# A change to a kernel

A Trainium2 kernel in raw Bass. Each change is traced through the code before it is run; then its result is given, and at the end why.

## The inputs

From the reference program:

~~~python
D_MODEL = 2048
BATCH = 1
SEQ = 256
DEPTH = 2
N_A_LAYERS = DEPTH // 2
N_B_LAYERS = DEPTH - N_A_LAYERS
RWKV_HEAD = 64
RWKV_HEADS = D_MODEL // RWKV_HEAD
D_DECAY_LORA = max(32, int(round(1.8 * D_MODEL ** 0.5 / 32)) * 32)
D_AAA_LORA = max(32, int(round(1.8 * D_MODEL ** 0.5 / 32)) * 32)
D_GATE_LORA = max(32, int(round(0.6 * D_MODEL ** 0.8 / 32)) * 32)
GN_EPS = 64e-5
MOBA_HEAD_DIM = 128
MOBA_HEADS = D_MODEL // MOBA_HEAD_DIM
MOBA_BLOCK = 256
MOBA_TOPK = 3
MOBA_Q_CHUNK = 32
NEG = -1e30
D_FF = ((8 * D_MODEL // 3 + 255) // 256) * 256
ALPHA = (2 * DEPTH) ** 0.25
BETA = (8 * DEPTH) ** -0.25
LN_EPS = 1e-5
kernel_name = "yoco_rwkv7_moba_deepnorm"
_drawn_inputs = setup_inputs
def setup_inputs(seed: int = 0) -> dict:
    key = jax.random.key(seed)
    ks = iter(jax.random.split(key, 40))
    f32 = jnp.float32
    D, F, H, N = D_MODEL, D_FF, RWKV_HEADS, RWKV_HEAD
    A, Bn = N_A_LAYERS, N_B_LAYERS
    HD = MOBA_HEADS * MOBA_HEAD_DIM
    def dense(shape, fan_in, scale=1.0):
        return jax.random.normal(next(ks), shape, f32) * (scale * fan_in ** -0.5)
    def noise(shape, s):
        return jax.random.normal(next(ks), shape, f32) * s
    ratio = jnp.arange(D, dtype=f32) / (D - 1)
    w0_base = -6.0 + 5.0 * ratio ** 0.85 + 0.5
    return {
        "x": jax.random.normal(next(ks), (BATCH, SEQ, D), f32),
        "a_mix": jax.random.uniform(next(ks), (A, 6, D), f32, 0.1, 0.9),
        "a_w_r": dense((A, D, D), D),
        "a_w_k": dense((A, D, D), D),
        "a_w_v": dense((A, D, D), D),
        "a_w_o": dense((A, D, D), D, BETA),
        "a_w0": w0_base[None, :] + noise((A, D), 0.1),
        "a_w1": dense((A, D, D_DECAY_LORA), D, 0.1),
        "a_w2": dense((A, D_DECAY_LORA, D), D_DECAY_LORA, 0.1),
        "a_a0": noise((A, D), 0.1),
        "a_a1": dense((A, D, D_AAA_LORA), D, 0.1),
        "a_a2": dense((A, D_AAA_LORA, D), D_AAA_LORA, 0.1),
        "a_g1": dense((A, D, D_GATE_LORA), D),
        "a_g2": dense((A, D_GATE_LORA, D), D_GATE_LORA),
        "a_k_k": 0.85 + noise((A, D), 0.02),
        "a_k_a": 1.0 + noise((A, D), 0.02),
        "a_r_k": -0.04 + noise((A, H, N), 0.02),
        "a_lnx_w": 1.0 + noise((A, D), 0.02),
        "a_lnx_b": noise((A, D), 0.02),
        "kv_w_k": dense((D, HD), D),
        "kv_w_v": dense((D, HD), D),
        "b_w_q": dense((Bn, D, HD), D),
        "b_w_o": dense((Bn, HD, D), HD, BETA),
        "ffn_w_gate": dense((DEPTH, D, F), D),
        "ffn_w_up": dense((DEPTH, D, F), D),
        "ffn_w_down": dense((DEPTH, F, D), F, BETA),
        "ln1_w": 1.0 + noise((DEPTH, D), 0.02),
        "ln1_b": noise((DEPTH, D), 0.02),
        "ln2_w": 1.0 + noise((DEPTH, D), 0.02),
        "ln2_b": noise((DEPTH, D), 0.02),
    }
def setup_inputs(seed=0):
    import zlib
    import numpy as np
    out = dict(_drawn_inputs(seed))
    spreads = {}
    factors = {'a_w1': 8.0,
     'a_w2': 8.0,
     'a_a0': 5.771,
     'a_a1': 8.0,
     'a_a2': 8.0,
     'a_k_k': 8.0,
     'a_k_a': 8.0,
     'a_r_k': 7.811,
     'a_lnx_w': 8.0,
     'a_lnx_b': 8.0}
    for name, (base, spread) in spreads.items():
        noise = np.random.default_rng([zlib.crc32(name.encode()), seed]).standard_normal(out[name].shape)
        drawn = base * np.exp(spread * noise) if base else spread * noise
        out[name] = __import__('jax').numpy.asarray(drawn.astype(out[name].dtype))
    for name, factor in factors.items():
        out[name] = (out[name] * factor).astype(out[name].dtype)
    return out
~~~

## The kernel

This version passes the check below. Parts that the changes do not touch are left out, as marked.

~~~python
from contextlib import ExitStack
import numpy as np
import concourse.bass as bass
from concourse import mybir
F32 = mybir.dt.float32
F32R = mybir.dt.float32r
ALU = mybir.AluOpType
ACT = mybir.ActivationFunctionType
AX = mybir.AxisListType
P = 128
D = 2048
T = 256
TT = T // P
KT = D // P
NB = 512
NJ = D // NB
FF = 5632
FT = FF // P
FB = FF // NB
KC = 2
RING = 4
PLAIN = 3
SOLID = 2
FK = 4
FU = FK * 2
CJ = KT // KC
CF = FT // KC
# ... lines 28 to 33 left out
EARLY = GROUPS // 2
# ... lines 35 to 88 left out
PH = {}
_c = _j = 0
for _name, _jobs, _per in (("proj", 10, CJ), ("wo", NJ, CJ), ("up0", 2 * FB, CJ), ("down0", NJ, CF), ("kvq", 12, CJ),
                           ("ao", NJ, CJ), ("up1", 2 * FB, CJ), ("down1", NJ, CF)):
    assert _c % RING == 0 and _j % 2 == 0
    PH[_name] = (_c, _j)
    _c += _jobs * _per - (WHOLE if _name == "wo" else 0)
    _j += _jobs
CHUNKS = _c
class Count:
# ... lines 99 to 105 left out
    def enter(self, i, per):
        self.start, self.per = self.n, per
        self.base = i * per + self.start
        self.n = 0
    def leave(self, trips):
        assert self.n == self.per, (self.n, self.per)
        self.base, self.n = 0, self.start + trips * self.per
def trunk(nc, x, rows, rwkv_rows, lora, w, consts, ln_rows, y):
    with ExitStack() as ctx:
        def sem(name):
            return ctx.enter_context(nc.semaphore(name))
        def sb(name, shape, dt=F32, stack=ctx):
            return stack.enter_context(nc.sbuf_tensor(name, shape, dt))
        stats = sb("stats", [P, TT, NJ, 6])
        mv = sb("mv", [P, TT, 2])
        var = sb("var", [P, TT])
        rstd = sb("rstd", [P, TT])
        small = sb("small", [P, 32])
        gsm = sb("gsm", [P, 5, 8])
        nsmall = sb("nsmall", [P, 48])
        idle = sb("idle", [P, 10])
        bsum = sb("bsum", [P, TT, 2 * PAIRS])
        asm = [sb(f"asm{n}", [P, 3, 2, 2]) for n in range(2)]
        pad_ring = sb("pad_ring", [P, 176])
        raw = sb("raw", [P, RING, KC, NB])
        with ExitStack() as early:
            rec2 = sb("rec2", [P, 8192], stack=early)
        whi = sb("whi", [P, RING, KC, NB], F32R)
        wlo = sb("wlo", [P, RING, KC, NB], F32R)
        with ExitStack() as early:
            a2t = sb("a2t", [P, 8192], stack=early)
        ahi = sb("ahi", [P, KT, T], F32R)
        alo = sb("alo", [P, KT, T], F32R)
        ident = sb("ident", [P, P])
        mixT = sb("mixT", [P, 6 * KT])
        lnT = sb("lnT", [P, 2 * 2 * 2 * KT])
# ... lines 142 to 147 stand in the diff
        ps = ctx.enter_context(nc.psum_tensor("ps", [P, 8, NB], F32))
        def carve(base, at, *shape):
            n = int(np.prod(shape))
            v = base[:, at:at + n]
            if len(shape) == 1:
                return v
            names = "abcd"[:len(shape)]
            return v.rearrange(f"p ({' '.join(names)}) -> p {' '.join(names)}", **{q: n for q, n in zip(names[:-1], shape[:-1])})
        KB = 256
        K_ = carve(big, 0, TT, D)
        L_ = carve(big, 16 * KB, TT, D)
        hw = carve(big, 32 * KB, T)
        ha = carve(big, 33 * KB, T)
        hg = carve(big, 34 * KB, 2, T)
        mtmp = carve(big, 36 * KB, 2, KC, T)
        R_ = carve(big, 40 * KB, TT, D)
        KN_ = carve(big, 56 * KB, TT, D)
        A_ = carve(big, 72 * KB, TT, D)
        xT = carve(big, 88 * KB, KT, T + 1)
        V_ = carve(big, 88 * KB, TT, D)
        xxT = carve(big, 104 * KB + KB // 2, KT, T)
        LK = big[:, 16 * KB:96 * KB].rearrange("p (n x) -> p n x", n=2)
        rowsn = carve(big, 121 * KB, P)
        rowsl = carve(big, 122 * KB, P)
        xn = K_
        w1 = carve(big, 56 * KB, KT, LR)
        a1 = carve(big, 62 * KB, KT, LR)
        g1 = carve(big, 40 * KB, KT, LG)
        w2 = carve(big, 0, D)
        a2 = carve(big, 8 * KB, D)
        places = {"a2t": [a2t, 0, 28 * KB], "rec2": [rec2, 0, 8192]}
# ... lines 179 to 184 left out
        masks = carve(big, 121 * KB, C_CAP - C_TI)
# ... lines 186 to 195 left out
        MQ = tmp("a2t", 2, 3, P)
        S = tmp("a2t", 2, 3, CHUNK)
        PC = carve(pad_ring, 0, 3, 2, 4)
        y_sq = carve(big, 32 * KB, TT, 2 * P)
        parb, parw = carve(a2t, 28 * KB, 2, 2 * P), carve(a2t, 30 * KB, 2, 2 * P)
        g2p = [tmp("rec2", 2, 2 * P) for _ in range(3)]
        E = carve(big, 36 * KB, 2, TT, 2 * P)
        BH = (A_, K_)
        rk = carve(big, 32 * KB, NB)
        ntmp = carve(big, 36 * KB, TT, NB)
        zf = carve(big, 104 * KB + KB // 2, WHOLE * KC, T)
        rawf = raw[:].rearrange("p s k n -> p s (k n)").rearrange("p s (k n) -> p s k n", k=FK)
        H = carve(common, 0, TT, D)
        Zn = carve(common, 16 * KB, TT, D)
        hF = carve(a2t, KT * T, KT, T)
# ... lines 211 to 216 stand in the diff
        okept = carve(big, 88 * KB, KEPT, 2, T)
        QKT = [carve(big, (100 + 4 * n) * KB, 2, 4 * P) for n in range(2)]
        Sm = [carve(big, (108 + 3 * n) * KB, 2, 3 * P) for n in range(2)]
        PT = [carve(big, (114 + 3 * n) * KB, 2, 3 * P) for n in range(2)]
        cap = carve(big, 120 * KB, 3 * P)
        raw_landed = [sem(f"raw_landed{s}") for s in range(RING)]
        hi_done, split_done, chunk_used = sem("hi_done"), sem("split_done"), sem("chunk_used")
        bank_free = [sem("bank_free0"), sem("bank_free1")]
# ... lines 225 to 233 left out
        masks_in, h0_in, wb_in, cap_in = (sem(n) for n in ("masks_in", "h0_in", "wb_in", "cap_in"))
# ... lines 235 to 258 left out
        y_out = sem("y_out")
        block = ctx.enter_context(nc.Block())
        @block.sync
        def _(sp):
            def chunk(c, s, src):
                if not isinstance(c, int) or c >= RING:
                    sp.wait_ge(split_done, c - (RING - 1))
                sp.dma_start(raw[:, s], src.rearrange("(k p) n -> p k n", p=P)).then_inc(raw_landed[s], 16)
            def stream(c0, mats, kt, col):
                for n, m in enumerate(mats):
                    for j in range(kt // KC):
                        c = n * (kt // KC) + j
                        chunk(c0 + c, c % RING, m[j * KC * P:(j + 1) * KC * P, col])
            def stream_first(c0, m):
                for ch in range(CJ):
                    if RING <= ch < RING + PLAIN:
                        sp.wait_ge(chunk_used, c0 + ch - RING + 1)
                    chunk(c0 + ch, ch % RING, m[ch * KC * P:(ch + 1) * KC * P, 0:NB])
            def blocks(c0, mats, kt, n, n0=0):
                per = len(mats) * kt // KC
                if per % RING:
                    with sp.Fori(0, n // 2) as i:
                        for b in range(2):
                            for j in range(kt // KC):
                                c = b * (kt // KC) + j
                                chunk(i * (2 * per) + (c0 + c), c % RING,
                                      mats[0][j * KC * P:(j + 1) * KC * P, bass.ds(i * (2 * NB) + (n0 + b) * NB, NB)])
                else:
                    with sp.Fori(0, n) as i:
                        stream(i * per + c0, mats, kt, bass.ds(i * NB + n0 * NB, NB))
            xv = x[0].rearrange("(t p) d -> p t d", p=P)
            for b in range(NJ):
                cs = slice(b * NB, (b + 1) * NB)
                sp.dma_start(xn[:, :, cs], xv[:, :, cs]).then_inc(x_in[b], 16)
            sp.wait_ge(wa1_in[1], 16)
            stream(0, [w["k"]], KT, slice(0, NB))
            for b in range(1, NJ):
                stream(b * CJ, [w["k"]], KT, slice(b * NB, (b + 1) * NB))
            blocks(PH["proj"][0] + NJ * CJ, [w["r"]], KT, NJ)
            blocks(PH["proj"][0] + 2 * NJ * CJ, [w["v"]], KT, SOLID)
            def load_g2(g):
                if g >= 3:
                    sp.wait_ge(gate_made, g - 2)
                sp.dma_start(g2p[g % 3], lora["g2"][:, g * 2 * P:(g + 1) * 2 * P].rearrange("(k p) n -> p k n", p=P)).then_inc(g2_in[g % 3], 16)
            for n in range(LATE * KT // FK):
                if n == RING:
                    sp.wait_ge(chunk_used, PH["wo"][0])
# ... lines 306 to 308 left out
                cs = slice((EARLY + n // (KT // FK)) * 2 * P, (EARLY + n // (KT // FK) + 1) * 2 * P)
                if n < RING:
                    sp.wait_ge(split_done, PH["wo"][0] - RING + n + 1)
                else:
                    sp.wait_ge(fill_used, n - RING + 1)
                sp.dma_start(rawf[:, s], w["v"][ch * FK * P:(ch + 1) * FK * P, cs].rearrange("(k p) n -> p k n", p=P)).then_inc(fill_landed[s], 16)
            for g in range(3, GROUPS):
                load_g2(g)
            for g in range(WHOLE):
                sp.wait_ge(fill_used, LATE * KT // FK - RING + g + 1)
                sp.dma_start(raw[:, g], w["o"][g * KC * P:(g + 1) * KC * P, 0:NB].rearrange("(k p) n -> p k n", p=P)).then_inc(fill_landed[g], 16)
            for e, (b, ch) in enumerate(ZOUT):
                if e < RING:
                    sp.wait_ge(w_used, e + 1)
                chunk(PH["wo"][0] + e, e % RING, w["o"][ch * KC * P:(ch + 1) * KC * P, b * NB:(b + 1) * NB])
            blocks(PH["wo"][0] + len(ZOUT), [w["o"]], KT, NJ - 2, 2)
            stream_first(PH["up0"][0], w["gate"][0])
            stream(PH["up0"][0] + CJ, [w["up"][0]], KT, slice(0, NB))
# ... lines 327 to 332 left out
            for e, (b, ch) in enumerate(OUT):
                chunk(PH["ao"][0] + e, e % RING, w["ao"][ch * KC * P:(ch + 1) * KC * P, b * NB:(b + 1) * NB])
            blocks(PH["ao"][0] + 2 * CJ, [w["ao"]], KT, NJ - 2, 2)
            stream_first(PH["up1"][0], w["gate"][1])
            stream(PH["up1"][0] + CJ, [w["up"][1]], KT, slice(0, NB))
            blocks(PH["up1"][0] + 2 * CJ, [w["gate"][1], w["up"][1]], KT, FB - 1, 1)
            blocks(PH["down1"][0], [w["down"][1]], FT, NJ)
            yv = y[0].rearrange("(t p) d -> p t d", p=P)
            for t in range(TT):
# ... lines 342 to 348 stand in the diff
            xv = x[0].rearrange("(t p) d -> p t d", p=P)
            nc.gpsimd.memset(idle[:], 0.0).then_inc(idle_set, 1)
            pool.wait_ge(idle_set, 1)
            def wait_aside(k, ready, value):
                pool.wait_ge(ready, value)
                nc.gpsimd.tensor_tensor(idle[:, k:k + 1], idle[:, 0:1], idle[:, 0:1], ALU.mult)
            nc.gpsimd.dma_start(ident[:], consts[:, C_ID:C_ID + P]).then_inc(id_in, 16)
            nc.gpsimd.dma_start(rowsn[0:6 * KT], rows).then_inc(rows_in, 16)
# ... lines 357 to 370 left out
            for n in range(NJ):
                if n:
                    pool.wait_ge(nk_done, n)
                nc.gpsimd.dma_start(rk, rwkv_rows[2, n * NB:(n + 1) * NB].partition_broadcast(P)).then_inc(rk_in, 16)
# ... lines 375 to 388 left out
            def naturals(g):
                cs = slice(g * 2 * P, (g + 1) * 2 * P)
                Pi, Pn, Pe = E[:, 0], E[:, 1], L_[:, :, cs]
                pool.wait_ge(decay_done, g + 1)
                then(5, nc.gpsimd.tensor_tensor(Pe, Pe, Pi, ALU.mult))
                nc.gpsimd.tensor_tensor(KN_[:, :, cs], KN_[:, :, cs], Pe, ALU.mult)
                nc.gpsimd.tensor_tensor(R_[:, :, cs], R_[:, :, cs], Pi, ALU.mult)
                for m in BH:
                    last = nc.gpsimd.tensor_tensor(m[:, :, cs], m[:, :, cs], Pn, ALU.mult)
# ... lines 398 to 400 left out
            def bonus(g):
                cs = slice(g * 2 * P, (g + 1) * 2 * P)
                def heads(m):
                    return m[:, :, cs].rearrange("p t (h i) -> p t h i", i=HD)
# ... lines 405 to 408 left out
                nc.gpsimd.tensor_tensor(KN_[:, :, cs], KN_[:, :, cs], across(parb[:, g % 2]), ALU.add).then_inc(bonus_set, 1)
            def finish(g):
                yv, vv, gv = (m[:, :, g * 2 * P:(g + 1) * 2 * P] for m in (R_, KN_, L_))
# ... lines 412 to 414 left out
                then(4, nc.gpsimd.tensor_tensor(yv, yv, across(parw[:, g % 2]), ALU.mult))
                then(5, nc.gpsimd.tensor_tensor(yv, yv, vv, ALU.add))
                nc.gpsimd.tensor_tensor(yv, yv, gv, ALU.mult).then_inc(zz_done, 1)
            naturals(0)
            pool.wait_ge(chunk_used, PH["wo"][0])
# ... lines 420 to 441 left out
            nc.gpsimd.dma_start(H, xv).then_inc(h0_in, 16)
# ... lines 443 to 447 left out
            load_wb(1, chunk_used, PH["kvq"][0])
            nc.gpsimd.dma_start(cap, consts[:, C_CAP:C_END]).then_inc(cap_in, 16)
            load_wb(2, qk_tr, STEPS)
            pool.wait_ge(chunk_used, PH["down1"][0])
            nc.gpsimd.dma_start(wb_last, lnw(3)).then_inc(wb_in, 16)
# ... lines 453 to 455 left out
        def _(pe):
            mm, tr = nc.tensor.matmul, nc.tensor.transpose
            def chunk(c, ch, parity, kt, hi, lo):
                s = (ch + (CF * parity if kt == FT else 0)) % RING
                pe.wait_ge(split_done, c + (ch + 1))
                for k2 in range(KC):
                    k = ch * KC + k2
                    for t in range(TT):
                        o, tok = ps[:, 2 * parity + t, :], slice(t * P, (t + 1) * P)
                        mm(o, hi[:, k, tok], whi[:, s, k2, :], start=(k == 0), stop=False)
                        mm(o, hi[:, k, tok], wlo[:, s, k2, :], start=False, stop=False)
                        last = mm(o, lo[:, k, tok], whi[:, s, k2, :], start=False, stop=(k == kt - 1))
                last.then_inc(chunk_used, 1)
            def job(c, u, parity, kt, hi, lo):
                pe.wait_ge(bank_free[parity], u + 1)
                for ch in range(kt // KC):
# ... lines 472 to 491 stand in the diff
                        last.then_inc(tile_done, 1)
            def last_two(c, j, kt, hi, lo):
                job(c, j // 2, 0, kt, hi, lo)
                last_job(c + kt // KC, j // 2, kt, hi, lo)
            def first_job(c, u, ready, ready0):
                pe.wait_ge(bank_free[0], u + 1)
                for ch in range(CJ):
                    pe.wait_ge(ready, ready0 + ch + 1)
                    chunk(c, ch, 0, KT, ahi, alo)
            def jobs(c0, j0, n, kt, hi, lo):
                per = kt // KC
                with pe.Fori(0, n // 2) as i:
                    for b in range(2):
                        job(i * (2 * per) + (c0 + b * per), i + j0 // 2, b, kt, hi, lo)
# ... lines 506 to 509 left out
            for g in range(KT // KC):
                pe.wait_ge(x_in[g * KC * P // NB], 16)
                if g >= 4:
                    pe.wait_ge(xt_copied, g - 3)
                for k2 in range(KC):
                    for t in range(TT):
                        k = g * KC + k2
                        last = tr(ps[:, 4 + g % 4, k2 * T + t * P:k2 * T + (t + 1) * P], xn[:, t, k * P:(k + 1) * P], ident[:])
                last.then_inc(xt_made, 1)
            pe.wait_ge(xt_copied, KT // KC)
            for n, (m, buf) in enumerate(((w1, L_), (a1, A_))):
                pe.wait_ge(wa1_in[n], 16)
                mx = buf.rearrange("p t (k n) -> p (t k) n", n=T)
                for k in range(KT):
                    pe.wait_ge(lmix_done, n * KT + k + 1)
                    last = mm(ps[0:LR, 4 + n, 0:T], m[:, k, :], mx[:, k, :], start=(k == 0), stop=(k == KT - 1))
# ... lines 526 to 528 left out
            for k in range(KT):
                pe.wait_ge(lmix_done, 2 * KT + k + 1)
                for m in range(2):
                    last = mm(ps[:, 6 + m, 0:T], g1[:, k, m * P:(m + 1) * P], mx[:, k, :], start=(k == 0), stop=(k == KT - 1))
# ... lines 533 to 536 left out
            for n in range(2 * NJ):
# ... lines 538 to 540 left out
                for t in range(TT):
                    last = mm(ps[:, 4 + 2 * (n % 2) + t, :], h[0:LR + 1, t * P:(t + 1) * P],
                              m[0:LR + 1, (n % NJ) * NB:(n % NJ + 1) * NB], start=True, stop=True)
# ... lines 544 to 549 left out
            def decays(g):
                cs = slice(g * 2 * P, (g + 1) * 2 * P)
# ... lines 552 to 554 left out
                mm(ps[:, 4], tri_i, L_[:, :, cs], start=True, stop=True)
# ... lines 556 to 727 left out
            def out_parts(n):
                for _ in range(n):
                    g, k2, t = part[0] // 4, part[0] // 2 % 2, part[0] % 2
# ... lines 731 to 801 left out
            for b in range(2):
                pe.wait_ge(bank_free[b], 6)
# ... lines 804 to 836 left out
            def z_chunk(e):
                b, ch = ZOUT[e]
                if ch == 0:
                    pe.wait_ge(bank_free[b], j // 2 + 1)
                pe.wait_ge(z_tr_done, ZMADE[ch])
                pe.wait_ge(split_done, c + e + 1)
                for k2 in range(KC):
                    k = ch * KC + k2
                    for t in range(TT):
                        o, tok, s = ps[:, 2 * b + t, :], slice(t * P, (t + 1) * P), e % RING
# ... lines 847 to 849 left out
                last.then_inc(chunk_used, 1)
# ... lines 851 to 855 left out
            def normed_job(n, name):
# ... lines 857 to 865 left out
                def plain(t, ch):
                    tok = slice(t * P, (t + 1) * P)
                    pe.wait_ge(ln_aff, (n * TT + t) * NJ + ch // 2 + 1)
                    pe.wait_ge(raw_landed[ch], (c // RING + 1) * 16)
# ... lines 870 to 872 left out
                    if t:
                        last.then_inc(chunk_used, 1)
                for b in range(NJ):
                    turned(0, b)
                pe.wait_ge(bank_free[0], j // 2 + 1)
# ... lines 878 to 888 left out
            def ffn(layer):
                c0, j0 = PH[f"up{layer}"]
                u0 = layer * FB
                def h_transposes(i):
                    pe.wait_ge(bank_free[1], i + (j0 // 2 + 2 - u0))
# ... lines 894 to 905 left out
                pe.wait_ge(bank_free[0], j // 2 + 1)
# ... lines 907 to 919 left out
            def heads_tr(i):
                pe.wait_ge(bank_free[i // 2 % 2], (j + i // 2) // 2 + 2)
# ... lines 922 to 957 left out
            def out_chunk(e):
                b, ch = OUT[e]
                if ch == 0:
                    pe.wait_ge(bank_free[b], PH["ao"][1] // 2 + 1)
                pe.wait_ge(olo_set, ch + 1)
                pe.wait_ge(split_done, PH["ao"][0] + e + 1)
                for k2 in range(KC):
                    k = ch * KC + k2
                    for t in range(TT):
                        o, tok, s = ps[:, 2 * b + t, :], slice(t * P, (t + 1) * P), e % RING
# ... lines 968 to 970 left out
                last.then_inc(chunk_used, 1)
            def linear(p, n):
                b, ch = p // 2 + 1, p % 2 * 4 + n
                if ch == 0:
                    pe.wait_ge(bank_free[b % 2], (j + b) // 2 + 1)
# ... lines 976 to 1007 left out
        def _(act):
            A = nc.scalar.activation
            def split_hi(c, u, n):
                for ch in range(n):
                    s = (c + ch if isinstance(c, int) else ch) % RING
                    act.wait_ge(raw_landed[s], ((c + ch) // RING + 1 if isinstance(c, int) else u + ch // RING + 1) * 16)
                    if not isinstance(c, int) or c + ch >= RING:
                        act.wait_ge(chunk_used, c + (ch - RING + 1))
                    nc.scalar.copy(whi[:, s], raw[:, s]).then_inc(hi_done, 1)
            act.wait_ge(rows_made, 2)
            nc.scalar.copy(mixT[:], ps[:, 0, 0:6 * KT]).then_inc(bank_free[0], 1)
            nc.scalar.copy(lnT[:], ps[:, 2, 0:P]).then_inc(bank_free[1], 1)
            for g in range(KT // KC):
                act.wait_ge(xt_made, g + 1)
                nc.scalar.copy(xT[:, g * KC:(g + 1) * KC, 1:T + 1], ps[:, 4 + g % 4, :].rearrange("p (k t) -> p k t", k=KC)).then_inc(xt_copied, 1)
            split_hi(0, 0, RING)
            def operand_hi(n, g):
                act.wait_ge(mix_done, n * (KT // KC) + g + 1)
                nc.scalar.copy(ahi[:, g * KC:(g + 1) * KC], xxT[:, g * KC:(g + 1) * KC] if n == 2 else mtmp[:, g % 2]).then_inc(mixhi_done, 1)
# ... lines 1027 to 1029 left out
            nc.scalar.copy(ha[0:LR], ps[0:LR, 5, 0:T]).then_inc(lora1_copied, 1)
# ... lines 1031 to 1041 left out
            def project(c0, n, dst, col=0):
                with act.Fori(0, n // 2) as i:
                    for b in range(2):
                        split_hi(i * (2 * CJ) + (c0 + b * CJ + RING), i * (2 * CJ // RING) + (c0 + b * CJ + RING) // RING, CJ)
                        act.wait_ge(chunk_used, i * (2 * CJ) + (c0 + (b + 1) * CJ))
                        nc.scalar.copy(dst[:, :, bass.ds(i * (2 * NB) + (col + b * NB), NB)], ps[:, 2 * b:2 * b + 2, :]).then_inc(bank_free[b], 1)
            def decays(g):
# ... lines 1049 to 1056 left out
                cs = slice(g * 2 * P, (g + 1) * 2 * P)
                A(L_[:, :, cs], L_[:, :, cs], ACT.Exp, scale=DECAY).then_inc(decay_done, 1)
            def evacuate(c0, b, dst):
                act.wait_ge(chunk_used, c0 + (b + 1) * CJ)
                nc.scalar.copy(dst[:, :, b * NB:(b + 1) * NB], ps[:, 2 * (b % 2):2 * (b % 2) + 2, :]).then_inc(bank_free[b % 2], 1)
            def square(n):
                act.wait_ge(sq_asked, n + 1)
                A(ntmp, KN_[:, :, n * NB:(n + 1) * NB], ACT.Square).then_inc(sq_done, 1)
# ... lines 1065 to 1086 left out
            act.wait_ge(bank_free[0], 6)
            act.wait_ge(bank_free[1], 6)
            def turned(g, a):
# ... lines 1090 to 1095 left out
                nc.scalar.copy(BK[:, a], ps[:, 5 + 2 * a].rearrange("p (n t c) -> p n t c", n=2, t=TT)).then_inc(q["bkT_set"], 1)
# ... lines 1097 to 1099 left out
            def value_part(g, a):
# ... lines 1101 to 1104 left out
                (nc.scalar.copy(dst, src) if a else move(dst, src)).then_inc(q["av_set"], 1)
            def outer(g, l, aside=None):
                act.wait_ge(ixt_made, 5 * g + l)
                if l < 5:
                    nc.scalar.copy(XT[g % 2][:, 0], ps[:, 0, T:2 * T]).then_inc(xt_kept, 1)
# ... lines 1110 to 1113 left out
                else:
                    nc.scalar.copy(XT[g % 2][:, 0], ps[:, 0, T:2 * T])
                    nc.scalar.copy(XT[g % 2][:, 1], ps[:, 2, 0:T]).then_inc(ixt_set, 1)
            def keep(g):
                act.wait_ge(fill_used, (g - EARLY + 1) * (KT // FK))
                nc.scalar.copy(V_[:, :, g * 2 * P:(g + 1) * 2 * P], ps[:, 3, :].rearrange("p (t c) -> p t c", t=TT)).then_inc(fill_copied, 1)
# ... lines 1120 to 1125 left out
            def solutions(g, a):
# ... lines 1127 to 1129 left out
                (nc.scalar.copy(UHW[:, a], src) if a else move(UHW[:, a], src)).then_inc(q["uhw_set"], 1)
# ... lines 1131 to 1136 left out
            def keep_gate(g):
                act.wait_ge(gate_made, g + 1)
                nc.scalar.copy(L_[:, :, g * 2 * P:(g + 1) * 2 * P], ps[:, 3, :].rearrange("p (t c) -> p t c", t=TT)).then_inc(gate_kept, 1)
            def keep_zt(g, bank):
                act.wait_ge(z_tr, g + 1)
                nc.scalar.copy(zf[:, KC * g:KC * (g + 1)], ps[:, bank, :].rearrange("p (k t) -> p k t", k=KC)).then_inc(zt_kept, 1)
# ... lines 1143 to 1197 left out
            def z_hi(g, src):
# ... lines 1199 to 1201 left out
                nc.scalar.copy(ahi[:, k], src).then_inc(zhi_done, 1)
# ... lines 1203 to 1206 left out
            split_hi(c, 0, 1)
            split_hi(c + 1, 0, 1)
            squares(GROUPS - 1)
            z_hi(6, z_bank(6))
            split_hi(c + 2, 0, 1)
            for g in range(WHOLE):
                z_hi(g, zf[:, KC * g:KC * (g + 1)])
            split_hi(c + 3, 0, 10)
            z_hi(7, z_bank(5))
            split_hi(c + 13, 0, len(ZOUT) + (NJ - 2) * CJ - 13)
            def quiet_jobs(c0, n, kt):
                per = kt // KC
                with act.Fori(0, n // 2 - 1) as i:
                    split_hi(i * (2 * per) + (c0 + RING), i * (2 * per // RING) + (c0 + RING) // RING, 2 * per)
                c = c0 + (n - 2) * per + RING
                split_hi(c, c // RING, 2 * per - RING)
            def norm_affine(n, c0):
                def affine(t):
                    for b in range(NJ):
                        act.wait_ge(ln_tr, (n * TT + t) * NJ + b + 1)
                        for k2 in range(4):
                            k = 4 * b + k2
                            ins = A(hF[:, k, t * P:(t + 1) * P], ps[:, 4 + b, k2 * P:(k2 + 1) * P], ACT.Identity,
                                    scale=lnT[:, (n * 2) * KT + k:(n * 2) * KT + k + 1],
                                    bias=lnT[:, (n * 2 + 1) * KT + k:(n * 2 + 1) * KT + k + 1])
                            if t == 0 and k < PLAIN:
                                ins.then_inc(hi_done, 1)
                        ins.then_inc(ln_aff, 1)
                affine(0)
                act.wait_ge(raw_landed[PLAIN], (c0 // RING + 1) * 16)
# ... lines 1237 to 1242 stand in the diff
                def hidden_hi(i, f0):
                    act.wait_ge(h_tr, i + 1)
                    A(hThi[:, f0, :], ps[:, 4:6, :].rearrange("p a (k t) -> p (a k) t", k=2), ACT.Copy).then_inc(hhi_done, 1)
                split_hi(c0 + RING, c0 // RING + 1, CJ)
                act.wait_ge(chunk_used, c0 + CJ)
                A(gtmp, ps[:, 0:2, :], ACT.Silu).then_inc(bank_free[0], 1)
                split_hi(c0 + RING + CJ, c0 // RING + 1 + CJ // RING, CJ)
                act.wait_ge(h_done, (1 if layer == 0 else 3) * TT)
                with act.Fori(0, FB - 1) as i:
                    c = i * (2 * CJ) + (c0 + 2 * CJ)
                    u = i * (2 * CJ // RING) + (c0 + 2 * CJ) // RING
                    split_hi(c + RING, u + 1, CJ)
                    act.wait_ge(h_tr, i + (u0 + 1))
                    act.wait_ge(chunk_used, c + CJ)
                    A(gtmp, ps[:, 0:2, :], ACT.Silu).then_inc(bank_free[0], 1)
                    hidden_hi(i + u0, bass.ds(i * 4, 4))
                    split_hi(c + (RING + CJ), u + (1 + CJ // RING), CJ)
# ... lines 1260 to 1266 stand in the diff
            c = PH["kvq"][0]
            for b in range(2):
                split_hi(c + RING + b * CJ, (c + RING + b * CJ) // RING, CJ)
                if b == 0:
                    act.wait_ge(h_done, 2 * TT)
                act.wait_ge(chunk_used, c + (b + 1) * CJ)
                nc.scalar.copy(Kn[:, :, b * NB:(b + 1) * NB], ps[:, 2 * b:2 * b + 2, :]).then_inc(bank_free[b], 1)
            project(c + 2 * CJ, 2, Kn, 2 * NB)
            project(c + NJ * CJ, NJ, Vn)
            q0 = c + 2 * NJ * CJ
            def keep_q(b):
                act.wait_ge(chunk_used, q0 + (b + 1) * CJ)
                nc.scalar.copy(Qn[:, :, b * NB:(b + 1) * NB], ps[:, 2 * (b % 2):2 * (b % 2) + 2, :]).then_inc(bank_free[b % 2], 1)
# ... lines 1280 to 1286 left out
            def keep_pt(i):
                act.wait_ge(pt_made, i + 1)
                nc.scalar.copy(PT[i % 2], ps[:, 4:6, 0:3 * P]).then_inc(pt_set, 1)
            def keep_out(i):
                act.wait_ge(o_made, i + 1)
                if i < KEPT:
                    nc.scalar.copy(okept[:, i], ps[:, 6:8, 0:T]).then_inc(o_kept, 1)
                    return
                act.wait_ge(chunk_used, min(PH["ao"][0], PH["ao"][0] - CJ + i + 1))
                nc.scalar.copy(ahi[:, 2 * i:2 * i + 2], ps[:, 6:8, 0:T]).then_inc(ohi_set, 1)
            def hand_over(i):
                act.wait_ge(chunk_used, PH["ao"][0] - CJ + i + 1)
                nc.scalar.copy(ahi[:, 2 * i:2 * i + 2], okept[:, i]).then_inc(ohi_set, 1)
            A(nsmall[:, 0:1], rstd[:, 0:1], ACT.Exp)
            split_hi(q0 + RING, 0, CJ)
            keep_q(0)
            for p in range(STEPS):
# ... lines 1304 to 1306 left out
                split_hi(ahead, 0, 1)
                if p == 5:
                    hand_over(0)
                split_hi(ahead + 1, 0, 1)
# ... lines 1311 to 1314 left out
                split_hi(ahead + 2, 0, 1)
# ... lines 1316 to 1318 left out
                split_hi(ahead + 3, 0, 1)
                if p == 5:
                    hand_over(3)
                if p:
                    keep_out(p - 1)
            c = PH["ao"][0] + 8 + RING
            split_hi(c, 0, 2)
            keep_pt(STEPS - 1)
            split_hi(c + 2, 0, 1)
            keep_out(STEPS - 1)
# ... lines 1329 to 1334 stand in the diff
            step = Count(dve_step)
            def then(ins):
                step.up(ins)
                dve.wait_ge(dve_step, step.now())
            def rsqrt_seed(dst, src, t):
                I32 = mybir.dt.int32
                then(V.tensor_scalar(t.bitcast(I32), src.bitcast(I32), 1, None, ALU.logical_shift_right))
                then(V.tensor_scalar(dst.bitcast(I32), t.bitcast(I32), -1.0, float(0x5F3759DF), ALU.mult, ALU.add))
# ... lines 1343 to 1350 left out
            def split_lo(c, n, s0=0):
                for ch in range(n):
                    s = (s0 + ch) % RING
                    dve.wait_ge(hi_done, c + (ch + 1))
                    V.tensor_tensor(wlo[:, s], raw[:, s], whi[:, s].bitcast(F32), ALU.subtract).then_inc(split_done, 1)
# ... lines 1356 to 1358 left out
            for g in range(KT // KC):
                dve.wait_ge(xt_copied, g + 1)
                k = slice(g * KC, (g + 1) * KC)
                V.tensor_tensor(xxT[:, k], xT[:, k, 0:T], xT[:, k, 1:T + 1], ALU.subtract).then_inc(xx_done, 1)
            dve.wait_ge(xx_done, KT // KC)
            dve.wait_ge(bank_free[0], 1)
# ... lines 1365 to 1374 left out
            def mix(n, m, g):
                if n:
                    dve.wait_ge(chunk_used, n * NJ * CJ - CJ + g + 1)
                if n < 2 and (g >= 2 or n):
                    dve.wait_ge(act_ready, n * (KT // KC) + g - 1)
                for k2 in range(KC):
                    k = g * KC + k2
                    ins = mixed(xxT[:, k] if n == 2 else mtmp[:, g % 2, k2], m, k)
                ins.then_inc(mix_done, 1)
            def tail(n, g):
                dve.wait_ge(mixhi_done, n * (KT // KC) + g + 1)
                V.tensor_tensor(alo[:, g * KC:(g + 1) * KC], xxT[:, g * KC:(g + 1) * KC] if n == 2 else mtmp[:, g % 2],
                                ahi[:, g * KC:(g + 1) * KC].bitcast(F32), ALU.subtract).then_inc(act_ready, 1)
            def normalise(n, part):
                cs = slice(n * NB, (n + 1) * NB)
                kn, b_, k_ = (m[:, :, cs] for m in (KN_, A_, K_))
                k_k, k_a = (bcast_row(R_[:, j, cs]) for j in range(2))
# ... lines 1392 to 1397 left out
                if part == 0:
                    dve.wait_ge(bank_free[n % 2], 2 + n // 2)
# ... lines 1400 to 1416 left out
            def bonus(n):
                cs = slice(n * NB, (n + 1) * NB)
                dve.wait_ge(bank_free[n % 2], 4 + n // 2)
# ... lines 1420 to 1427 left out
            def quiet(c0, n, kt=KT):
                per = kt // KC
# ... lines 1430 to 1507 left out
            def group_norm(i, part):
                cs = slice(i * 2 * P, (i + 1) * 2 * P)
                yv = R_[:, :, cs]
# ... lines 1511 to 1519 left out
                elif part == 1:
                    V.tensor_tensor(heads(yv), heads(yv), per_head(gsm[:, 1]), ALU.subtract).then_inc(y_centred, 1)
# ... lines 1522 to 1531 left out
                else:
                    V.tensor_tensor(heads(yv), heads(yv), per_head(gsm[:, 3]), ALU.mult).then_inc(y_normed, 1)
            dve.wait_ge(chunk_used, PH["wo"][0])
# ... lines 1535 to 1584 left out
            def z_lo(g, src):
                k = slice(g * KC, (g + 1) * KC)
                dve.wait_ge(zhi_done, ZMADE[g])
                V.tensor_tensor(alo[:, k], src, ahi[:, k].bitcast(F32), ALU.subtract).then_inc(z_tr_done, 1)
            def z_bank(bank):
                return ps[:, bank, :].rearrange("p (k t) -> p k t", k=KC)
            def finish(g):
                yv, vv, gv = (m[:, :, g * 2 * P:(g + 1) * 2 * P] for m in (R_, KN_, L_))
                dve.wait_ge(parw_in[g % 2], 16 * (g // 2 + 1))
                dve.wait_ge(gate_kept, g + 1)
                then(V.tensor_tensor(yv, yv, bcast_row(parw[:, g % 2]), ALU.mult))
                then(V.tensor_tensor(yv, yv, vv, ALU.add))
                V.tensor_tensor(yv, yv, gv, ALU.mult).then_inc(last_z, 1)
# ... lines 1598 to 1616 left out
            def residual(c0, kt, n):
                per = kt // KC
                done = [c0 + (b + 1) * per for b in range(NJ)]
                if n in (0, 2):
                    order = (ZOUT, OUT)[n // 2]
                    done = [c0 + 1 + max(e for e, (b, _) in enumerate(order) if b == 0)] + [c0 + len(order) + m * per for m in range(3)]
                at = c0 + RING + {0: 9, 1: 1, 2: 2 * CJ - RING, 3: 1}[n]
                ends = [n + RING for n in done[:3]] + done[3:]
                if n in (0, 2):
                    ends[0] -= 1
# ... lines 1627 to 1634 stand in the diff
                    dve.wait_ge(chunk_used, done[b])
                    if b == 0 and n == 0:
                        dve.wait_ge(h0_in, 16)
                    cs = slice(b * NB, (b + 1) * NB)
                    V.scalar_tensor_tensor(out=Zn[:, :, cs], in0=H[:, :, cs], scalar=ALPHA, in1=ps[:, 2 * (b % 2):2 * (b % 2) + 2, :],
                                           op0=ALU.mult, op1=ALU.add).then_inc(bank_free[b % 2], 1)
                    dve.wait_ge(bank_free[b % 2], (c_jobs[n] + b) // 2 + 2)
                    for t in range(TT):
                        V.bn_stats(stats[:, t, b, :], Zn[:, t, cs])
            def last_block(c0, kt, n, t):
                c_next = c0 + NJ * kt // KC - (WHOLE if n == 0 else 0)
                cs = slice((NJ - 1) * NB, NJ * NB)
                if t == 0:
                    dve.wait_ge(tile_done, n + 1)
                else:
                    dve.wait_ge(chunk_used, c_next)
                ins = V.scalar_tensor_tensor(out=Zn[:, t, cs], in0=H[:, t, cs], scalar=ALPHA, in1=ps[:, 2 + t, :], op0=ALU.mult, op1=ALU.add)
                if t == 0 and c_next == CHUNKS:
                    then(ins)
                elif t == 0:
                    ins.then_inc(split_done, 1)
                    dve.wait_ge(split_done, c_next + 1)
                else:
                    ins.then_inc(bank_free[1], 1)
                    dve.wait_ge(bank_free[1], (c_jobs[n] + NJ - 1) // 2 + 2)
                then(V.bn_stats(stats[:, t, NJ - 1, :], Zn[:, t, cs]))
                then(V.bn_aggr(mv[:, t, :], stats[:, t]))
                I32 = mybir.dt.int32
                x, hx, y0, q = (m[:, t:t + 1] for m in (var, small[:, TT:2 * TT], rstd, small))
                ins = V.tensor_scalar(hx, mv[:, t, 1:2], LN_EPS, -0.5, ALU.add, ALU.mult)
                if c_next < CHUNKS:
                    ins.then_inc(split_done, 1)
# ... lines 1667 to 1672 left out
            def centred(t, b):
                cs = slice(b * NB, (b + 1) * NB)
                V.tensor_scalar(Zn[:, t, cs], Zn[:, t, cs], mv[:, t, 0:1], rstd[:, t:t + 1], ALU.subtract, ALU.mult).then_inc(xhat_done, 1)
            def split_act(n, g):
                dve.wait_ge(ln_aff, (n * TT + 1) * NJ + g // 2 + 1)
                k = slice(g * KC, (g + 1) * KC)
                then(V.tensor_copy(ahi[:, k], hF[:, k]))
                V.tensor_tensor(alo[:, k], hF[:, k], ahi[:, k].bitcast(F32), ALU.subtract).then_inc(ln_hi, 1)
            def norm(n, c_prev, kt, c0):
                for t in range(TT):
                    last_block(c_prev, kt, n, t)
# ... lines 1684 to 1690 left out
                dve.wait_ge(chunk_used, c0 + PLAIN)
                for g in range(PLAIN):
                    split_act(n, g)
            c_jobs = [PH["wo"][1], PH["down0"][1], PH["ao"][1], PH["down1"][1]]
            def natural(n, t, j):
                if j == 0:
                    dve.wait_ge(wb_in, (n + 1) * 16)
                    then(V.tensor_tensor(H[:, t], Zn[:, t], wb[:, 0], ALU.mult))
                else:
                    V.tensor_tensor(H[:, t], H[:, t], wb[:, 1], ALU.add).then_inc(h_done, 1)
# ... lines 1701 to 1709 left out
            def ffn(layer):
                c0, j0 = PH[f"up{layer}"]
                u0 = layer * FB
                def multiply(c_end, up_seen):
                    dve.wait_ge(bank_free[0], up_seen)
                    dve.wait_ge(chunk_used, c_end)
                    V.tensor_tensor(gtmp, gtmp, ps[:, 2:4, :], ALU.mult).then_inc(bank_free[1], 1)
                def hidden_lo(i, f0):
                    dve.wait_ge(hhi_done, i + 1)
                    V.tensor_tensor(hTlo[:, f0, :], ps[:, 4:6, :].rearrange("p a (k t) -> p (a k) t", k=2),
                                    hThi[:, f0, :].bitcast(F32), ALU.subtract).then_inc(hlo_done, 1)
# ... lines 1721 to 1762 left out
            def out_lo(i):
                dve.wait_ge(ohi_set, i + 1)
                V.tensor_tensor(alo[:, 2 * i:2 * i + 2], okept[:, i] if i < KEPT else ps[:, 6:8, 0:T],
                                ahi[:, 2 * i:2 * i + 2].bitcast(F32), ALU.subtract).then_inc(olo_set, 1)
# ... lines 1767 to 1794 left out
            residual(PH["down1"][0], FT, 3)
            dve.wait_ge(wb_in, 4 * 16)
            for t in range(TT):
                last_block(PH["down1"][0], FT, 3, t)
                for b in range(NJ):
                    cs = slice(b * NB, (b + 1) * NB)
                    V.scalar_tensor_tensor(out=Zn[:, t, cs], in0=Zn[:, t, cs], scalar=mv[:, t, 0:1], in1=wb_last[:, 0, cs],
                                           op0=ALU.subtract, op1=ALU.mult).then_inc(xhat_done, 1)
# ... lines 1803 to 1809 stand in the diff
    import concourse.bacc as bacc
    from concourse.bass_utils import run_bass_kernel_spmd as run
    nc = bacc.Bacc("TRN2", target_bir_lowering=False, num_devices=1)
    arrays = {}
    def give(name, a):
        a = np.ascontiguousarray(a)
        arrays[name] = a
        return nc.dram_tensor(name, a.shape, mybir.dt.from_np(a.dtype), kind="ExternalInput").ap()
# ... lines 1818 to 1820 left out
    rwkv_rows = give("rwkv_rows", np.stack([i["a_k_k"][0], i["a_k_a"][0], i["a_r_k"][0].reshape(D), i["a_lnx_w"][0], i["a_lnx_b"][0]]))
# ... lines 1822 to 1826 left out
    ln = give("ln_rows", np.stack([np.stack([np.stack([i[f"ln{n}_w"][l], i[f"ln{n}_b"][l]]) for n in (1, 2)]) for l in range(DEPTH)]))
# ... lines 1828 to 1831 left out
~~~

## The check

Each version is built for the chip and then run in the instruction-level simulator with its race detector on. The run must end, and the outputs must be finite and agree with the reference within bounds. A version can fail by a data race, a semaphore race, a deadlock, NaN or inf, wrong values, a read of memory that it has not written, or a refusal by the build. The simulator fills memory that was never written with NaN and refuses most reads of bytes that still belong to an earlier tile.

## Change 1, to the kernel above

~~~diff
--- before.py
+++ after.py
@@ -142,6 +142,8 @@
         pad_big = sb("pad_big", [P, 32])
         with ExitStack() as early:
             big = sb("big", [P, 124 * 256], stack=early)
+        with ExitStack() as early:
+            held = sb("held", [P, 36 * 256], F32R, stack=early)
         common = sb("common", [P, 36 * 256])
         hThi = sb("hThi", [P, FT, T], F32R)
         hTlo = sb("hTlo", [P, FT, T], F32R)
@@ -211,6 +213,11 @@
         gtmp = carve(common, 32 * KB, TT, NB)
         wb = carve(big, 40 * KB, 2, D)
         wb_last = carve(a2t, 0, 2, D)
+        spare = alo.rearrange("p (s k m) t -> p s k (m t)", s=RING, k=KC)
+        done = carve(held, 0, TT, D)
+        done_k = [done[:, t, 0:KC * NB].rearrange("p (k n) -> p k n", k=KC) for t in range(TT)]
+        held_hi = [spare[:, 0], spare[:, 2], done_k[0], carve(held, 32 * KB, KC, NB)]
+        held_lo = [spare[:, 1], spare[:, 3], done_k[1], done[:, :, KC * NB:KC * NB + NB]]
         Kn = carve(big, 40 * KB, TT, D)
         Vn = carve(big, 56 * KB, TT, D)
         Qn = carve(big, 72 * KB, TT, D)
@@ -342,7 +349,7 @@
                 for b in range(NJ):
                     cs = slice(b * NB, (b + 1) * NB)
                     sp.wait_ge(h_done, 3 * TT + t * NJ + b + 1)
-                    sp.dma_start(yv[:, t, cs], H[:, t, cs]).then_inc(y_out, 16)
+                    sp.dma_start(yv[:, t, cs], Zn[:, t, cs]).then_inc(y_out, 16)
             sp.wait_ge(y_out, 16 * TT * NJ)
         @block.gpsimd
         def _(pool):
@@ -472,20 +479,22 @@
                     chunk(c, ch, parity, kt, hi, lo)
             def last_job(c, u, kt, hi, lo):
                 per = kt // KC
+                kept = 2 * RING if c + per == CHUNKS else RING
                 pe.wait_ge(bank_free[1], u + 1)
-                for ch in range(per - RING):
+                for ch in range(per - kept):
                     chunk(c, ch, 1, kt, hi, lo)
                 for t in range(TT):
                     tok = slice(t * P, (t + 1) * P)
-                    for ch in range(per - RING, per):
+                    for ch in range(per - kept, per):
                         s = (ch + (CF if kt == FT else 0)) % RING
+                        wh, wl = (held_hi[ch - per + kept], held_lo[ch - per + kept]) if ch < per - RING else (whi[:, s], wlo[:, s])
                         if t == 0:
                             pe.wait_ge(split_done, c + ch + 1)
                         for k2 in range(KC):
                             k = ch * KC + k2
-                            mm(ps[:, 2 + t, :], hi[:, k, tok], whi[:, s, k2, :], start=False, stop=False)
-                            mm(ps[:, 2 + t, :], hi[:, k, tok], wlo[:, s, k2, :], start=False, stop=False)
-                            last = mm(ps[:, 2 + t, :], lo[:, k, tok], whi[:, s, k2, :], start=False, stop=(k == kt - 1))
+                            mm(ps[:, 2 + t, :], hi[:, k, tok], wh[:, k2, :], start=False, stop=False)
+                            mm(ps[:, 2 + t, :], hi[:, k, tok], wl[:, k2, :], start=False, stop=False)
+                            last = mm(ps[:, 2 + t, :], lo[:, k, tok], wh[:, k2, :], start=False, stop=(k == kt - 1))
                         if t == 1:
                             last.then_inc(chunk_used, 1)
                     if t == 0:
@@ -1237,6 +1246,14 @@
                 act.wait_ge(chunk_used, c0 + PLAIN - RING + 1)
                 nc.scalar.copy(whi[:, PLAIN], raw[:, PLAIN]).then_inc(hi_done, 1)
                 affine(1)
+            def held_out():
+                act.wait_ge(bank_free[0], (PH["down1"][1] + NJ - 2) // 2 + 2)
+                for ch in range(CHUNKS - 2 * RING, CHUNKS):
+                    s, late = ch % RING, ch >= CHUNKS - RING
+                    act.wait_ge(raw_landed[s], (ch // RING + 1) * 16)
+                    if late:
+                        act.wait_ge(chunk_used, ch - 2 * RING + 1)
+                    nc.scalar.copy(whi[:, s] if late else held_hi[ch - CHUNKS + 2 * RING], raw[:, s]).then_inc(hi_done, 1)
             def ffn(layer):
                 c0, _ = PH[f"up{layer}"]
                 u0 = layer * FB
@@ -1260,7 +1277,7 @@
                 c = PH[f"down{layer}"][0] + RING
                 split_hi(c, c // RING, 1)
                 hidden_hi(u0 + FB - 1, slice((FB - 1) * 4, FB * 4))
-                split_hi(c + 1, c // RING, NJ * CF - RING - 1)
+                split_hi(c + 1, c // RING, NJ * CF - RING - 1 - layer * 2 * RING)
             norm_affine(0, PH["up0"][0])
             ffn(0)
             norm_affine(1, PH["kvq"][0])
@@ -1329,6 +1346,7 @@
             split_hi(c + 3, 0, NJ * CJ - 8 - RING - 3)
             norm_affine(2, PH["up1"][0])
             ffn(1)
+            held_out()
         @block.vector
         def _(dve):
             V = nc.vector
@@ -1627,8 +1645,10 @@
                 for b in range(NJ):
                     for ch in range(at, ends[b]):
                         s = ch % RING
+                        e = ch - CHUNKS + 2 * RING
+                        wh, wl = (held_hi[e], held_lo[e]) if 0 <= e < RING else (whi[:, s], wlo[:, s])
                         dve.wait_ge(hi_done, ch + 1)
-                        V.tensor_tensor(wlo[:, s], raw[:, s], whi[:, s].bitcast(F32), ALU.subtract).then_inc(split_done, 1)
+                        V.tensor_tensor(wl, raw[:, s], wh.bitcast(F32), ALU.subtract).then_inc(split_done, 1)
                     at = ends[b]
                     if b == NJ - 1:
                         break
@@ -1803,7 +1823,7 @@
                 for b in range(NJ):
                     cs = slice(b * NB, (b + 1) * NB)
                     dve.wait_ge(xhat_done, (3 * TT + t) * NJ + b + 1)
-                    V.scalar_tensor_tensor(out=H[:, t, cs], in0=Zn[:, t, cs], scalar=rstd[:, t:t + 1], in1=wb_last[:, 1, cs],
+                    V.scalar_tensor_tensor(out=Zn[:, t, cs], in0=Zn[:, t, cs], scalar=rstd[:, t:t + 1], in1=wb_last[:, 1, cs],
                                            op0=ALU.mult, op1=ALU.add).then_inc(h_done, 1)
 _OUT = ((1, T, D), "float32")
 def kernel(**inputs):
~~~

### Trace

1. Hunks in order.
   - Allocation: `held` [P, 9216] F32R, opened and closed on an `early` stack just before `common`.
   - Views: `spare` over `alo`; `done`, `done_k`, `held_hi`, `held_lo` over `held` and `spare`.
   - Sync: the output DMA source changes from `H` to `Zn`.
   - PE `last_job`: `kept` is 8 instead of 4 for the final job; choice of the moving operands `wh`, `wl`.
   - ACT: new `held_out`, which uses `bank_free[0]`, `raw_landed`, `chunk_used`, `hi_done`.
   - ACT: the `split_hi` count in down1 shrinks by 8; `held_out()` is called after `ffn(1)`.
   - DVE `residual`: destination and source selection by `e`.
   - DVE final loop: output goes to `Zn` in place.

2. Addresses. `big` is 124*256 words and is released before `common` (36), `hThi` (44) and `hTlo` (44) are allocated; 36+44+44 = 124, so these three lie over `big`. `held` is opened and released in the same way, so it lies over `common`, with no growth. Word ranges in `common`: H 0..4096, Zn 4096..8192, gtmp 8192..9216.
   `done_k[0]` is H[:,0,0:1024] and `done_k[1]` is H[:,1,0:1024]. `done[:, :, 1024:1536]` is H column block 2. `carve(held, 32*KB, KC, NB)` is exactly gtmp and ends at 9216, in bounds. H block 3 (1536:2048) and all of Zn stay untouched.

3. `spare`: KT = 16 = s4·k2·m2, and (m t) = 2*256 = 512, contiguous in `alo`. Each `spare[:, s]` is [P, 2, 512], and the four fill the 4096 words of `alo`. The `alo` handle is rearranged directly, whereas `raw[:]` is indexed first; the documented form `tensor.rearrange(...)` does not insist on an index, but no printed line rearranges a handle from `sb`. This remains a small build risk.

4. Do other live tensors share `alo`? `a2t` (8192 words) was released before `ahi` and `alo`, so `hF = carve(a2t, KT * T, ...)` is the `alo` bytes and `wb_last = carve(a2t, 0, 2, D)` is the `ahi` bytes. The late DMA of `wb_last` covers words 0..4096 only and misses `spare`. `hF` and `alo` serve the up1 matmuls; down1 multiplies by the hidden tensors. PE's increments of `chunk_used` for down1 come after those matmuls, which start and complete in program order as the Trainium skill's TensorE page states. ACT has waited for such counts before `held_out`. Closed.

5. Chunk numbering. Let B = PH["down1"][0], divisible by 4. per = CF = 22, NJ = 4, CHUNKS = B+88. ACT `c = B+4`: one chunk B+4, then `split_hi(c + 1, ..., 88-4-1-8 = 75)` covers B+5..B+79. `held_out` covers B+80..B+87, so `hi_done` stays gapless. For layer 0 the subtraction is 0.
   In DVE `residual`, `ends` = B+26, B+48, B+70, B+88. `e = ch - CHUNKS + 8` is 0..3 for B+80..B+83 only; earlier phases give negative `e` and keep the ring. PE: c = B+66, plain `ch` 0..13 are B+66..B+79; kept 14..17 are B+80..B+83, indices 0..3 in `held_*`; 18..21 are B+84..B+87, in ring slots (18+22)%4 = 0 through 3. B+84 has slot 0 too. All three engines agree.

6. When are H blocks 0..2 free? ACT: `act.wait_ge(bank_free[0], (PH["down1"][1] + NJ - 2) // 2 + 2)`. Jobs before down1: 10+4+22+4+12+4+22 = 78, so the target is 80//2+2 = 42. `bank_free[0]` receives one initial increment and one per even job; jobs 0,2,...,80 are 41, total 42, reached by the DVE `scalar_tensor_tensor` of b=2. DVE waits for the same value itself. It had already waited on each of b=0 and b=1 through `dve.wait_ge(bank_free[b % 2], ...)`, so all three reads of H are complete. DVE's own writes of `held_lo[2]` and `[3]` follow those waits. Closed.
   gtmp: its last readers are PE transposes, before PE's later down1 increments of `chunk_used`, already observed by ACT. Closed.

7. Is raw data intact? The loader waits `split_done >= c - 3`, so chunk B+84 enters slot 0 only after DVE has split B+80, and DVE acts only after ACT's `hi_done`. `raw_landed[s]` at (ch//4+1)*16 counts one load of that slot per four chunks, with no second load in flight on the same semaphore, since the loader is held back. Closed.

8. Ring reuse for the late chunks. B+84 writes `whi[:, 0]`. Its previous occupant is B+76, since B+80 went to `held_hi[0]`. The wait is `chunk_used >= B+77`, meaning B+76 is used. The last, B+87, waits B+80, meaning B+79 in slot 3. DVE's write of `wlo` in the same slot follows `hi_done` for that chunk and inherits the order. Closed.

9. Can it deadlock? PE counts B+80 after the 14 plain chunks, before the kept pass whose increments come only with t=1. The largest ACT wait is B+80, so nothing in ACT waits on the t=1 increments. ACT's pause for value 42 needs DVE b=2, which needs `split_done` through B+70 (ACT has passed B+79 only as PE allows) and `chunk_used` B+66. PE's plain chunks up to B+79 need the ring splits and, at the start of the last job, `bank_free[1]` from DVE b=1: ACT reaches B+79 after `chunk_used` B+76, which PE gives without any held chunk. No cycle.

10. PE arithmetic. `start` stays on k=0 in `chunk`; for each t the kept pass runs k = 28..43 and stops at k=43. Tile 0 is in bank 2 and tile 1 in bank 3, so DVE reading bank 2 after `tile_done` does not meet PE in bank 3. `wh[:, k2, :]` and `wl[:, k2, :]` are [P, 512] with unit step in each view, including `done[:, k2, 1024:1536]`. `held` and `alo` are declared F32R and written by a copy or subtraction into F32R, so operand typing matches `whi`. The bitcast of `wh` keeps the element size.

11. During PE's t=1 pass, DVE handles t=0. `last_block` reads H[:,0,1536:2048] and writes Zn[:,0,1536:2048], disjoint from all held views. The old final write to H[:, t, cs] would have struck held chunks; the new one writes Zn. PE does not read Zn then. Closed.

12. Final in-place write: `in0=Zn`, `out=Zn` cover identical elements with the same pattern, after `dve.wait_ge(xhat_done, ...)` for the block. The Trainium skill's VectorE page warns of partial overlap between source and destination; this overlap is exact. DMA waits `h_done` 3*TT + t*NJ + b + 1 and reads that block; no later instruction writes that block again, as the later steps of the same t write other blocks and t=1 work touches Zn[:, 1] only. Closed.

13. Weighing. The riskiest access is ACT and DVE writing held weights over H blocks 0..2, closed by the `bank_free[0]` wait at 42; next is the late reuse of ring slots, closed by `chunk_used >= ch - 7`. The direct `alo.rearrange` is not settled by a printed line. The forecast is that the version passes.

Verdict before the run: it passes the check (chance of passing: 87 in 100).

### Result

The version passed the check. It also gave the right result on a Trainium2 chip.

## Why change 1 passed

A near version failed with a data race:

~~~text
RaceCondition: Single-core race (core 0)
WRITE(ahi) without proper synchronization with prior op WRITE(a2t) that updates wb_in to 64, but this WRITE only waited on wb_in >= 48. The prior op is SDMA packets on SWDGE queue 0 (qPoolDynamic) engines 0,1,2,3,4,5,6,7,8,9,10,11,12,13,14,15 (#37 on engine 0).
Prior Instruction I-2066 :  PL DMACopy wait:S[chunk_used]>=676 out=[dt.float32@a2t_set:[[8192, 128], [1, 4096]]] in=[dt.float32@ln_rows_set+12288:[[0, 128], [1, 4096]]] queue=qPoolDynamic mode=Copy oob_is_err=True cce_op=AluOpType.bypass single_packet=False ant_dge_precooked=False  update:S[wb_in]+=16
[cut]
~~~

From that version to this one (the hunks that bear on the fault; 2 others are left out):

~~~diff
--- before.py
+++ after.py
@@ -143,4 +143,6 @@
         with ExitStack() as early:
             big = sb("big", [P, 124 * 256], stack=early)
+        with ExitStack() as early:
+            held = sb("held", [P, 36 * 256], F32R, stack=early)
         common = sb("common", [P, 36 * 256])
         hThi = sb("hThi", [P, FT, T], F32R)
@@ -205,5 +207,4 @@
         ntmp = carve(big, 36 * KB, TT, NB)
         zf = carve(big, 104 * KB + KB // 2, WHOLE * KC, T)
-        held_hi, held_lo = (m.rearrange("p (s k m) t -> p s k (m t)", s=RING, k=KC) for m in (ahi, alo))
         rawf = raw[:].rearrange("p s k n -> p s (k n)").rearrange("p s (k n) -> p s k n", k=FK)
         H = carve(common, 0, TT, D)
@@ -213,4 +214,9 @@
         wb = carve(big, 40 * KB, 2, D)
         wb_last = carve(a2t, 0, 2, D)
+        spare = alo.rearrange("p (s k m) t -> p s k (m t)", s=RING, k=KC)
+        done = carve(held, 0, TT, D)
+        done_k = [done[:, t, 0:KC * NB].rearrange("p (k n) -> p k n", k=KC) for t in range(TT)]
+        held_hi = [spare[:, 0], spare[:, 2], done_k[0], carve(held, 32 * KB, KC, NB)]
+        held_lo = [spare[:, 1], spare[:, 3], done_k[1], done[:, :, KC * NB:KC * NB + NB]]
         Kn = carve(big, 40 * KB, TT, D)
         Vn = carve(big, 56 * KB, TT, D)
@@ -344,5 +350,5 @@
                     cs = slice(b * NB, (b + 1) * NB)
                     sp.wait_ge(h_done, 3 * TT + t * NJ + b + 1)
-                    sp.dma_start(yv[:, t, cs], H[:, t, cs]).then_inc(y_out, 16)
+                    sp.dma_start(yv[:, t, cs], Zn[:, t, cs]).then_inc(y_out, 16)
             sp.wait_ge(y_out, 16 * TT * NJ)
         @block.gpsimd
@@ -1242,4 +1248,5 @@
                 affine(1)
             def held_out():
+                act.wait_ge(bank_free[0], (PH["down1"][1] + NJ - 2) // 2 + 2)
                 for ch in range(CHUNKS - 2 * RING, CHUNKS):
                     s, late = ch % RING, ch >= CHUNKS - RING
@@ -1247,5 +1254,5 @@
                     if late:
                         act.wait_ge(chunk_used, ch - 2 * RING + 1)
-                    nc.scalar.copy((whi if late else held_hi)[:, s], raw[:, s]).then_inc(hi_done, 1)
+                    nc.scalar.copy(whi[:, s] if late else held_hi[ch - CHUNKS + 2 * RING], raw[:, s]).then_inc(hi_done, 1)
             def ffn(layer):
                 c0, _ = PH[f"up{layer}"]
@@ -1816,5 +1824,5 @@
                     cs = slice(b * NB, (b + 1) * NB)
                     dve.wait_ge(xhat_done, (3 * TT + t) * NJ + b + 1)
-                    V.scalar_tensor_tensor(out=H[:, t, cs], in0=Zn[:, t, cs], scalar=rstd[:, t:t + 1], in1=wb_last[:, 1, cs],
+                    V.scalar_tensor_tensor(out=Zn[:, t, cs], in0=Zn[:, t, cs], scalar=rstd[:, t:t + 1], in1=wb_last[:, 1, cs],
                                            op0=ALU.mult, op1=ALU.add).then_inc(h_done, 1)
 _OUT = ((1, T, D), "float32")
~~~

The riskiest choice is where the four held chunks live. `a2t` is 8192 words over `ahi` and `alo`, 4096 each, and `wb_last = carve(a2t, 0, 2, D)` covers exactly `ahi`. Its DMA on the Pool queue waits only for `chunk_used` 676, which is `PH["down1"][0]`. The near version put `held_hi` in `ahi` and copied there from ACT. The message says this write had waited only for `wb_in >= 48`, while the DMA raises it to 64; the printed wait for 64, `dve.wait_ge(wb_in, 4 * 16)`, comes after `residual`. The deciding rule, from the message and the code, is that a DMA's write and another engine's write to the same bytes need an ordering wait.

Now two high and low pairs use `spare` in `alo`, and the other two use `held`, which lies over dead H blocks 0 to 2 and `gtmp`. No held chunk touches `ahi`. The new places need protection of their own: `act.wait_ge(bank_free[0], (PH["down1"][1] + NJ - 2) // 2 + 2)` equals 42, reached when DVE has read H for block 2. The final result goes to `Zn`, and the output DMA reads it there, so the t=0 result cannot overwrite weights PE still reads for t=1. Removing either of these guards was not run.

The trace in hindsight. The forecast was right. Step 4 decided it: the `wb_last` DMA covers words 0..4096 and "misses `spare`", the overlap that the near version hit. Step 6 recounts correctly: 78 jobs come before down1, and one initial increment plus 41 even jobs gives 42. Steps 11 and 12 close the move of the output to `Zn`. Step 6's claim that the last readers of `gtmp` are PE transposes rests on left-out lines; the clean race detector supports their order. The result settles step 3's doubt: the direct `alo.rearrange` builds.

To carry over. When late data is parked in a buffer thought dead, list every alias of its bytes, including DMA destinations issued from another queue, and find the wait that orders each with the new write. Here also check that the reused region's last read, and any later result write to it, are ordered around the parked data.
